# A change to a kernel

A Trainium2 kernel in raw Bass. Each change is traced through the code before it is run; then its result is given, and at the end why.

## The inputs

From the reference program:

~~~python
D_MODEL = 2048
BATCH = 1
SEQ = 256
DEPTH = 1
N_META = 16
BLOCK = 128
PAD = BLOCK - N_META
MIX_W = D_MODEL
GROUP_W = MIX_W // 4
SSM_W = GROUP_W
SSM_H = 16
SSM_G = SSM_W // SSM_H
SSM_P = 64
ML_HEADS = 4
ML_DH = GROUP_W // ML_HEADS
ML_CONV = 4
FX_HEADS = 4
FX_DH = GROUP_W // FX_HEADS
POOL_WINDOWS = (2, 4, 8, 16)
POOL_GW = GROUP_W // len(POOL_WINDOWS)
D_FF = 4 * D_MODEL
EPS = 1e-6
NEG = -1e30
IN_SPLIT = (SSM_W, GROUP_W, GROUP_W, GROUP_W, GROUP_W, ML_HEADS, ML_HEADS, GROUP_W, GROUP_W, GROUP_W, FX_HEADS, GROUP_W)
IN_COLS = sum(IN_SPLIT)
F32 = jnp.float32
_first_inputs = first_inputs
_narrow_inputs = first_inputs
DEPTH_2 = 2
MLA_HEADS = 8
MLA_NOPE_DIM = 128
MLA_ROPE_DIM = 64
MLA_V_DIM = 128
Q_LORA_RANK = 512
KV_LORA_RANK = 256
MLA_WIDTH = MLA_HEADS * MLA_V_DIM
RET_HEADS = 8
RET_QK_DIM = 128
RET_V_DIM = 128
RET_WIDTH = RET_HEADS * RET_V_DIM
RET_CHUNK = 128
MIX_WIDTH = MLA_WIDTH + RET_WIDTH
D_FF_2 = 4 * D_MODEL
Q_BLOCK = 128
def setup_inputs(seed=0):
    out = dict(first_inputs(seed))
    for name, value in second_inputs(seed + 1).items():
        if name != "x":
            out[name + "_2"] = value
    return out
def setup_inputs(seed=0):
    import zlib
    import numpy as np
    out = dict(_drawn_inputs(seed))
    spreads = {}
    factors = {'attn_norm_2': 8.0,
     'q_norm_2': 8.0,
     'kv_norm_2': 8.0,
     'w_uq_2': 4.157,
     'beta_attn_2': 64.0,
     'beta_ret_2': 8.0,
     'mlp_norm_2': 8.0,
     'final_norm_2': 7.726}
    for name, (base, spread) in spreads.items():
        noise = np.random.default_rng([zlib.crc32(name.encode()), seed]).standard_normal(out[name].shape)
        drawn = base * np.exp(spread * noise) if base else spread * noise
        out[name] = __import__('jax').numpy.asarray(drawn.astype(out[name].dtype))
    for name, factor in factors.items():
        out[name] = (out[name] * factor).astype(out[name].dtype)
    return out
~~~

## The kernel

This version passes the check below. Parts that the changes do not touch are left out, as marked.

~~~python
import math
from contextlib import ExitStack
import numpy as np
import concourse.bass as bass
from concourse import mybir
F32 = mybir.dt.float32
F32R = mybir.dt.float32r
I32 = mybir.dt.int32
ALU = mybir.AluOpType
ACT = mybir.ActivationFunctionType
AX = mybir.AxisListType
P = 128
D = 2048
KD = D // P
CHUNKS = D // 512
SEQ = 256
RT = SEQ // P
# ... lines 18 to 31 left out
ST = SSM_G * SSM_P // P
# ... lines 33 to 38 left out
C_Q, C_KV, C_KR, C_RQ, C_RK, C_RV, C_RG = 0, 512, 768, 832, 1856, 2880, 3904
HEADS2 = 8
DN, DR = 128, 64
MLA_SCALE = (DN + DR) ** -0.5
RET_SCALE = 128 ** -0.5
ROPE_BASE = 10000.0
LOG_GAMMA = [math.log1p(-2.0 ** (-5 - h)) for h in range(HEADS2)]
# ... lines 46 to 53 left out
def constants():
# ... lines 55 to 63 left out
    parts = dict(
        ident=np.eye(P),
        eps=np.full((P, 1), EPS),
        mask_mla=np.concatenate([tri, zero, tri], 1),
        mask_fox=np.concatenate([zero[:, :META], tri, zero[:, :META], zero, tri], 1),
        mask_ml=np.concatenate([-tri.T, zero, -tri.T], 1),
        rel=np.where(q >= t, q - t, 1e9),
# ... lines 71 to 73 left out
    at, place = 0, {}
# ... lines 75 to 78 left out
NORM = dict(ss=1, rsr=1, tr=8, trhi=8, xt=8)
STAGES = dict(
    first_norm=dict(ss=1, rsr=1, xn=2, tr=KD, trhi=KD, xt=KD), w_in1=dict(quad=10, tile=18, evA=36),
    w_out=dict(quad=5, done=3), post=dict(sq=RT, ssum=RT, ss=RT, mo0=CHUNKS, mo1=2, resid0=CHUNKS, resid=CHUNKS),
    pre_ffn=NORM, up=dict(quad=16, tile=48, uph=64, upd=64), down=dict(quad=16, sth=64, stl=64, done=RT * CHUNKS - 1),
    col=dict(col=1), pre_attn=NORM, w_in2a=dict(quad=4, evA=4, evD=4, done=RT * CHUNKS - 1),
# ... lines 85 to 91 stand in the diff
PROJECTED = {0: (COL_U, T_U), 2: (COL_FQ, T_FQ), 3: (COL_FQ + 512, T_FK), 4: (COL_FQ + 1024, T_FV),
             5: (COL_MQ, T_MQ), 6: (COL_MQ + 512, T_MK), 7: (COL_PU, T_PU), 8: (COL_MQ + 1024, T_MV),
             9: (COL_MQ + 1536, T_MO)}
LAST = 9
def tiles_before(q):
    return 0 if q == 0 else 4 * (q - 1)
MIX_PANELS = [("mix", 0), ("glu", 0), ("glu", 1), ("mix", 1), ("glu", 2), ("glu", 3)] + [("mix", i) for i in range(2, 16)]
MIX_ORDER = (4, 5, 6, 7, 0, 1, 2, 3)
def mix_bank(r, n):
    return 4 * (n // 2) + 2 * r + n % 2
LAYER = ("col", "pre_attn", "w_in2a", "w_in2b", "w_in2c", "lora_norm", "w_uq", "w_ukv", "rope",
# ... lines 103 to 108 stand in the diff
    def __init__(self):
        self.n = {k: 0 for stage in STAGES.values() for k in stage}
        self.per_layer = {k: sum(STAGES[s].get(k, 0) for s in LAYER) for k in self.n}
    def stage(self, name):
        at = {}
        for k, steps in STAGES[name].items():
# ... lines 115 to 120 left out
    def peek(self, name):
        n = dict(self.n)
        at = self.stage(name)
        self.n = n
        return at
# ... lines 126 to 130 left out
def build(nc, A, out, place, n_const):
    with ExitStack() as ctx:
        def sb(name, shape, dtype=F32):
            return ctx.enter_context(nc.sbuf_tensor(name, shape, dtype))
        raw = sb("raw", [P, 4, 2048])
        whi = sb("whi", [P, 2, 2048], F32R)
        wlo = sb("wlo", [P, 2, 2048], F32R)
# ... lines 138 to 151 left out
        ss = sb("ss", [P, 24])
        ss_parts = ss[:, 16:24]
        rs = sb("rs", [P, 16])
        R_ATTN, R_Q, R_KV, R_MLA, R_FFN, R_POST = 0, 2, 4, 6, 8, 10
        ps = ctx.enter_context(nc.psum_tensor("ps", [P, 8, 512], F32))
        def const(name, rows=P):
            at, n = place[name]
            return cst[0:rows, at:at + n]
        ident = const("ident")
# ... lines 161 to 172 left out
        WORK = 36 * L
# ... lines 174 to 178 left out
        zb = carve(big, WORK + 1024, 2, ST, 32)
# ... lines 180 to 207 left out
        mo = carve(big, 0, RT, D)
        junk = big[:, 4096:6144]
# ... lines 210 to 213 left out
        proj = carve(big, 0, RT, W_IN2)
        qn = carve(big, RT * W_IN2, RT, HEADS2, DN + DR)
        HW = RT * W_IN2 + RT * 1536
        qkT = carve(big, HW, 2, 512)
        soft = carve(big, HW + 1024, 2, 384)
        prob = carve(big, HW + 1792, 2, 384)
        probT = carve(big, HW + 2560, 2, 384)
        kv = carve(under, 4608, RT, HEADS2, 256)
        qrT = carve(small, 0, 2, SEQ)
        krT = carve(small, 512, SEQ)
        decay = carve(small, 768, 2, SEQ)
        hl = sb("hl", [P, 8, 8])
        gstat = carve(small, 1344, 4, 16)
# ... lines 227 to 234 left out
        pos_i = sb("pos_i", [P, RT], I32)
        names = ["raw0", "raw1", "raw2", "raw3", "rawg0", "rawg1", "rawg2", "rawg3",
                 "ar", "bct", "bt", "bu", "bur", "col", "cols", "cpy", "ct", "cv1", "cv2", "dS", "em", "evA",
                 "evD", "evT", "fe", "fin", "fl", "fmix", "fn", "fp", "fsc", "ft", "fv", "fx", "g1", "g2",
                 "g3", "g4", "g5", "gel", "gn", "gsh", "gst", "hi", "hn", "ld_cst", "ld_dt", "dtr", "ld_gain", "ld_gb",
                 "ld_pos", "ld_pw", "ld_rows", "ld_ssm", "ld_x", "ld_xm", "ld_xr", "lo", "mix", "mlx", "msc", "g3f", "fxs", "fxl", "pxs", "pxl", "sxs", "sxl", "mxs", "mxl",
# ... lines 241 to 247 stand in the diff
            return ps[0:rows, bank, at:at + n]
        def chunk_done(at, i):
            return (sig["pan"], at["end"]) if i == at["chunks"] - 1 else (sig["done"], at["done"] + i + 1)
        @block.sync
        def _(sp):
            st = Steps()
            def quad(Q, src, view, first=False):
                for u in range(4):
                    if not first:
                        sp.wait_ge(sig["lo"], 4 * Q + u - 3)
                    sp.dma_start(view(raw[:, u, :]), src(u)).then_inc(sig[f"raw{u}"], 16)
# ... lines 259 to 268 left out
            def tokens(r, loaded):
                sp.dma_start(x[:, r, :], A["x"][0, r * P:(r + 1) * P, :]).then_inc(sig[loaded], 16)
            tokens(0, "ld_x")
            sp.dma_start(xm, A["meta_tokens"]).then_inc(sig["ld_xm"], 16)
            tokens(1, "ld_x1")
            with nc.allow_non_contiguous_dma(reason="vectors"):
                def vector(row, src):
                    t, at = divmod(row, P)
                    sp.dma_start(colrow[t][at:at + src.shape[0], :], src).then_inc(sig["ld_rows2" if t else "ld_rows"], 16)
                rows_of = lambda v: v.rearrange("o (k n) -> (o k) n", n=P)
                sp.dma_start(dt_rows, A["ssm_log_dt"].rearrange("o (j g) -> (o j) g", g=2)).then_inc(sig["ld_dt"], 16)
# ... lines 280 to 318 left out
            for n, (kind, i) in enumerate(MIX_PANELS):
                u = n % 4
                sp.wait_ge(sig["lo"], 4 * Q + n - 3)
                if kind == "mix":
                    kp, c0 = MIX_ORDER[i % 8], i // 8 * 1024
                    sp.dma_start(raw[:, u, :].rearrange("p (k n) -> p k n", k=2),
                                 w[kp * 256:kp * 256 + 256, c0:c0 + 1024].rearrange("(k p) n -> p k n", p=P))\
                        .then_inc(sig[f"raw{u}"], 16)
# ... lines 327 to 338 left out
            for layer in range(DEPTH2):
# ... lines 340 to 355 left out
                Q = st.stage("w_o")["quad"]
                for part, rows0 in ((0, HEADS2 * P), (1, 0)):
                    with sp.Fori(0, 2) as i:
                        quad(Q + 2 * part + i, lambda u: w[bass.ds(i * 512 + rows0 + u * P, P), :], plain(D))
                mlp(of("w_up_2"), of("w_down_2"))
                for name in ("col", "pre_attn", "lora_norm", "rope", "heads", "mixed", "add_o", "pre_ffn",
# ... lines 362 to 373 stand in the diff
            mm, tr = pe.matmul, pe.transpose
            def panel_rows(s, chunks, x_of, start, stop, at=0, bank_of=lambda r, n: 4 * r + n, free=None, done=False):
                parts = ((0, whi), (0, wlo), (1, whi))
                if free or done:
                    order = [(r, n, *pw) for r in range(RT) for n in range(len(chunks)) for pw in parts]
                else:
                    order = [(r, n, *pw) for r in range(RT) for pw in parts for n in range(len(chunks))]
                for r, n, part, w in order:
# ... lines 382 to 387 left out
                    if done and part == 1 and (r, n) != (RT - 1, len(chunks) - 1):
                        last.then_inc(sig["done"], 1)
# ... lines 390 to 392 left out
            def need_panel(Q, u):
                pe.wait_ge(sig["lo"], 4 * Q + u + 1)
            def rows(name, ready=None, free=None, first=0, x_of=xT_of):
                at = st.stage(name)
                chunks = [(n * 512, 512) for n in range(4)]
                for k in range(KD):
# ... lines 399 to 401 left out
                    panel_rows(k % 2, chunks, x_of((first + k) % KD), k == 0, k == KD - 1, free=free if k == 0 else None,
                               done=k == KD - 1).then_inc(sig["pan"], 1)
            def tile_banks(at, tile, ready):
                for b in range(KD // 2):
# ... lines 406 to 409 left out
                    last.then_inc(sig["tr"], 1)
            def keep_busy(n):
                for _ in range(n):
                    mm(psum(0, P), ident, ident, start=True, stop=True)
            def norm(name, resid, mo0=None):
                at = st.stage(name)
                if mo0 is not None:
                    pe.wait_ge(sig["mo0"], mo0 + 1)
# ... lines 418 to 420 left out
                return at
            def tiles_left(at):
                return lambda r, n: pe.wait_ge(sig["xt"], at["xt"] + 4 * r + n + 1)
            def up(norm_at):
                at = st.stage("up")
# ... lines 426 to 432 stand in the diff
                            if u == 0 and wait_tiles:
                                pe.wait_ge(sig["upd"], g4 + j - 7)
                            for kk in range(4):
# ... lines 436 to 441 stand in the diff
                                last = mm(psum(bank + j, SEQ), wlo[:, u % 2, c:c + P], xT[:, k, 0:SEQ],
                                          start=False, stop=k == KD - 1)
                            if u == 3 and j < 3:
                                last.then_inc(sig["tile"], 1)
                        last.then_inc(sig["pan"], 1)
# ... lines 447 to 452 left out
            def down(up_at):
# ... lines 454 to 458 left out
                def four(Q, k4, start, stop):
                    for u in range(4):
                        need_panel(Q, u)
                        pe.wait_ge(sig["stl"], k4 + u + 1)
                        panel_rows(u % 2, chunks, lambda part, r: stage[:, u, part * SEQ + r * P:part * SEQ + (r + 1) * P],
                                   start and u == 0, stop and u == 3, free=left if start and u == 0 else None,
                                   done=stop and u == 3).then_inc(sig["pan"], 1)
# ... lines 466 to 472 left out
            tr(psum(0, P), colrow[0], ident).then_inc(sig["cpy"], 1)
            norm_at = st.stage("first_norm")
            def rows_in(k0, k1):
                for k in range(k0, k1):
                    if k >= 4:
                        pe.wait_ge(sig["xt"], norm_at["xt"] + k - 3)
# ... lines 479 to 482 left out
                    last.then_inc(sig["tr"], 1)
            pe.wait_ge(sig["xmn"], 1)
# ... lines 485 to 674 left out
            def glu_panel(n, j):
# ... lines 676 to 681 left out
                for part in range(2):
                    for kk in range(4):
                        c = kk * 256 + part * P
                        hi, lo = whi[:, s, c:c + P], wlo[:, s, c:c + P]
# ... lines 686 to 740 left out
            for layer in range(DEPTH2):
# ... lines 742 to 753 left out
                def latents():
                    pe.wait_ge(sig["evA"], b["evA"] + 4)
                    pe.wait_ge(sig["evD"], b["evD"] + 4)
                    for n, bank in enumerate(LATENT_BANKS):
# ... lines 758 to 761 left out
                        last.then_inc(sig["tr"], 1)
                for k in range(KD):
# ... lines 764 to 767 left out
                    if k % 2:
                        last.then_inc(sig["pan"], 1)
# ... lines 770 to 772 left out
                def left_by_c(r, n):
                    if r == n == 0:
                        pe.wait_ge(sig["xt"], lora["xt"] + 2)
                    bank = Q_BANKS[r][n]
                    if bank % 4 < 2:
                        copied(c)(r, bank % 4)
                for k in range(4):
                    need_panel(at["quad"], k)
                    panel_rows(k % 2, [(0, 512), (512, 512), (1024, 512)],
                               lambda part, r: stage[:, k, part * SEQ + r * P:part * SEQ + (r + 1) * P],
                               k == 0, k == 3, bank_of=lambda r, n: Q_BANKS[r][n],
                               free=left_by_c if k == 0 else None, done=k == 3).then_inc(sig["pan"], 1)
                evq, at = at, st.stage("w_ukv")
                pe.wait_ge(sig["xt"], lora["xt"] + 3)
                def left_by_q(half):
                    def wait(r, n):
                        bank = 4 * r + 2 * half + n
# ... lines 790 to 792 left out
                for u in range(4):
                    half, k = divmod(u, 2)
                    need_panel(at["quad"], u)
                    panel_rows(u % 2, [(0, 512), (512, 512)], xT_of(k), k == 0, k == 1,
                               bank_of=lambda r, n: 4 * r + 2 * half + n,
                               free=left_by_q(half) if k == 0 else None).then_inc(sig["pan"], 1)
                evk, rope = at, st.stage("rope")
                at = st.stage("heads")
                def head_transposes(i):
                    if i == 0:
                        pe.wait_ge(sig["rope"], rope["rope"] + 1)
                        pe.wait_ge(sig["evA"], evk["evA"] + 2)
# ... lines 805 to 811 stand in the diff
                            q = proj[:, r, C_RQ + h * P:C_RQ + (h + 1) * P]
                            k = proj[:, r, C_RK + h * P:C_RK + (h + 1) * P]
                        else:
                            q, k = qn[:, r, h, 0:DN], kv[:, r, h, 0:DN]
                        tr(psum(i % 2, P, at=r * P), q, ident)
                        last = tr(psum(i % 2, P, at=SEQ + r * P), k, ident)
                    if i >= 8:
                        for r in range(RT):
                            last = tr(psum(6, P, DR, at=r * P), qn[:, r, h, DN:DN + DR], ident)
                        if i == 8:
                            for r in range(RT):
                                last = tr(psum(6, P, DR, at=SEQ + r * P), proj[:, r, C_KR:C_KR + DR], ident)
# ... lines 824 to 829 stand in the diff
                        pe.wait_ge(sig["dS"], at["dS"] + i - 1)
                    t = qkT[:, i % 2, :]
                    bank = 2 + i % 2
                    if i < 8:
                        mm(psum(bank, SEQ), t[:, SEQ:SEQ + P], t[:, 0:SEQ], start=True, stop=True)
                        last = mm(psum(bank, P, at=SEQ), t[:, SEQ + P:2 * SEQ], t[:, P:SEQ], start=True, stop=True)
# ... lines 836 to 841 left out
                    last.then_inc(sig["sc"], 1)
                def prob_transposes(i):
                    m = i - 8
                    pe.wait_ge(sig["pr"], at["pr"] + m + 1)
                    if m >= 2:
                        pe.wait_ge(sig["pt"], at["pt"] + m - 1)
                    for b in range(3):
                        last = tr(psum(4 + i % 2, P, at=b * P), prob[:, i % 2, b * P:(b + 1) * P], ident)
                    last.then_inc(sig["xp"], 1)
                def head_values(i):
                    h = i % 8
                    if i < 8:
                        pe.wait_ge(sig["dS"], at["dS"] + i + 1)
                        p = soft[:, i % 2, :]
                        v = [proj[:, r, C_RV + h * P:C_RV + (h + 1) * P] for r in range(RT)]
                    else:
# ... lines 858 to 864 stand in the diff
                    mm(psum(7, P), p[:, 0:P], v[0], start=True, stop=True)
                    mm(psum(7, P, at=P), p[:, P:SEQ], v[0], start=True, stop=False)
                    mm(psum(7, P, at=P), p[:, SEQ:384], v[1], start=False, stop=True).then_inc(sig["vv"], 1)
                for step in range(16 + 4):
                    if step < 16:
                        head_transposes(step)
                    if 1 <= step < 17:
# ... lines 872 to 877 stand in the diff
                        head_values(step - 4)
                at = st.stage("mixed")
                def mixer(b):
                    if b == 0:
                        pe.wait_ge(sig["ret"], at["ret"] + 1)
                    if b == 4:
                        pe.wait_ge(sig["mla"], at["mla"] + 1)
                tile_banks(at, lambda k, r: qn[:, r, k - 8, 0:DN] if k >= 8 else
                           proj[:, r, C_RQ + k * P:C_RQ + (k + 1) * P], mixer)
                rows("w_o", free=tiles_left(at), first=8)
# ... lines 888 to 892 left out
        def _(act):
            st = Steps()
            fn = act.activation
            def split(Q, u, width, used=True):
                act.wait_ge(sig[f"raw{u}"], 16 * (Q + 1))
                if used:
                    act.wait_ge(sig["pan"], 4 * Q + u - 1)
                act.copy(whi[:, u % 2, 0:width], raw[:, u, 0:width]).then_inc(sig["hi"], 1)
# ... lines 901 to 925 left out
            def norm(name, gains, at_big, col):
                at = st.stage(name)
                def square(r):
                    fn(big[:, at_big + r * D:at_big + (r + 1) * D], x[:, r, :], ACT.Square,
                       accum_out=ss[:, col + r:col + r + 1])
# ... lines 931 to 940 left out
                Q, t0, u0 = at["quad"], at["tile"], at["upd"]
# ... lines 942 to 969 left out
            def square_chunks(r, chunks, bank_of, scale, done=None):
                for i, n in enumerate(chunks):
                    if done is not None:
                        act.wait_ge(*chunk_done(done, len(chunks) * r + i))
                    last = fn(mo[:, r, n * 512:(n + 1) * 512], psum(bank_of(r, n)), ACT.Square, scale=scale,
                              accum_out=ss_parts[:, 4 * r + n:4 * r + n + 1])
# ... lines 976 to 1045 left out
            def fox_exp(h):
                act.wait_ge(sig["fp"], h + 1)
                for r, (c0, c1) in enumerate(((0, META + P), (META + P, 416))):
                    last = fn(fox_p[:, c0:c1], fox_p[:, c0:c1], ACT.Exp, scale=DH ** -0.5, bias=hl[:, h, r:r + 1],
                              accum_out=hl[:, h, 2 + r:3 + r])
# ... lines 1051 to 1195 left out
            for layer in range(DEPTH2):
# ... lines 1197 to 1213 left out
                def latent_squares():
                    act.wait_ge(sig["evD"], a["evD"] + 2)
                    act.wait_ge(sig["evA"], a["evA"] + 2)
                    for r in range(RT):
                        fn(spare[:, 512 * r:512 * r + 512], proj[:, r, C_Q:C_KV], ACT.Square,
                           accum_out=ss[:, R_Q + r:R_Q + r + 1])
                        fn(spare[:, 1024 + 256 * r:1280 + 256 * r], proj[:, r, C_KV:C_KR], ACT.Square,
                           accum_out=ss[:, R_KV + r:R_KV + r + 1])
                lora = dict(st.peek("lora_norm"))
                def latent_scales():
                    act.drain()
                    fn(rs[:, R_Q:R_Q + RT], ss[:, R_Q:R_Q + RT], ACT.Sqrt, scale=1.0 / (C_KV - C_Q), bias=eps)
                    fn(rs[:, R_KV:R_KV + RT], ss[:, R_KV:R_KV + RT], ACT.Sqrt, scale=1.0 / (C_KR - C_KV), bias=eps)\
                        .then_inc(sig["ss"], 1)
                def latents_hi(banks, place):
                    for n in banks:
                        act.wait_ge(sig["tr"], lora["tr"] + n + 1)
# ... lines 1231 to 1241 left out
                def c_rows():
                    rows_of(c, proj[:, 0, 4096:W_IN2], width)
                    act.wait_ge(sig["pan"], 4 * c["quad"] + 8)
# ... lines 1245 to 1249 left out
                for r in range(RT):
                    fn(proj[:, r, C_RG:W_IN2], proj[:, r, C_RG:W_IN2], ACT.Silu)
                def q_rows():
                    act.wait_ge(sig["rsr"], lora["rsr"] + 1)
                    flat = qn[:, 0, :, :].rearrange("p h n -> p (h n)")
                    for bank in Q_LEAVE[0]:
                        n = Q_BANKS[0].index(bank)
# ... lines 1257 to 1265 stand in the diff
                           psum(2 * half + n), ACT.Copy, scale=rs[:, R_KV:R_KV + 1]).then_inc(sig["evA"], 1)
                st.stage("rope")
                at = st.stage("heads")
                mixed, w_o = st.peek("mixed"), st.peek("w_o")
                def transposed(i):
# ... lines 1271 to 1324 stand in the diff
                    fn(rs[:, R_MLA:R_MLA + RT], ss[:, R_MLA:R_MLA + RT], ACT.Sqrt, scale=1.0 / (HEADS2 * DN), bias=eps)\
                        .then_inc(sig["mx"], 1)
                    norm_hi(mixed, lcol[:, V_BETA:V_BETA + KD], first=8)
                quad(at["quad"], D, {1: mixed_hi}, begun=1)
                with act.Fori(1, 4) as i:
                    quad(at["quad"] + i, D)
# ... lines 1331 to 1339 left out
            for half in range(2):
                act.wait_ge(sig["xf"], 2 * half + 2)
                c = slice(half * 1024, half * 1024 + 1024)
                last = fn(big[:, 4096 + half * 1024:5120 + half * 1024], x[:, 0, c], ACT.Square,
                          accum_out=ss_parts[:, half:half + 1])
            last.then_inc(sig["sq"], 1)
            for i, (c0, c1) in enumerate(((0, 1024), (1024, 1536), (1536, 2048))):
                act.wait_ge(sig["resid"], last_resid + c1 // 512)
                last = fn(big[:, 6144 + c0:6144 + c1], x[:, 1, c0:c1], ACT.Square, accum_out=ss_parts[:, 4 + i:5 + i])
            last.then_inc(sig["sq"], 1)
            act.wait_ge(sig["ssum"], st.n["ssum"] + 1)
            fn(rs[:, 0:RT], ss[:, 0:RT], ACT.Sqrt, scale=1.0 / D, bias=eps).then_inc(sig["ss"], 1)
            act.wait_ge(sig["rsr"], st.n["rsr"] + 1)
            for half in range(2):
# ... lines 1354 to 1359 stand in the diff
            tt, ts, stt, copy = dve.tensor_tensor, dve.tensor_scalar, dve.scalar_tensor_tensor, dve.tensor_copy
            MUL, ADD, SUB = ALU.mult, ALU.add, ALU.subtract
            def split(Q, u, width):
                dve.wait_ge(sig["hi"], 4 * Q + u + 1)
                tt(wlo[:, u % 2, 0:width], raw[:, u, 0:width], whi[:, u % 2, 0:width].bitcast(F32), SUB).then_inc(sig["lo"], 1)
# ... lines 1365 to 1382 left out
            def norm_lo(at, gains, first=0, banks=range(KD // 2)):
                for b in banks:
# ... lines 1385 to 1389 left out
                    last.then_inc(sig["xt"], 1)
            def norm(name, gains, col, power, product, extra=None, pool_lo=False):
                at, Q = st.stage(name), st.peek(product)["quad"]
                def scales():
                    dve.wait_ge(sig["ss"], at["ss"] + 1)
# ... lines 1395 to 1399 left out
                    last.then_inc(sig["rsr"], 1)
# ... lines 1401 to 1409 left out
            def up(then, extra={}):
                at = st.stage("up")
                Q, h0 = at["quad"], at["uph"]
# ... lines 1413 to 1510 left out
            pr = lambda i: prm[:, i, :]
# ... lines 1512 to 1831 left out
            for layer in range(DEPTH2):
# ... lines 1833 to 1837 left out
                def banks_to(dst, width, done, first, scale):
                    for n, c0 in enumerate(range(0, width, 512)):
                        w = min(512, width - c0)
                        dve.wait_ge(*chunk_done(done, first + n))
                        ts(dst[:, c0:c0 + w], psum(4 + n, w), scale, None, MUL).then_inc(sig["evD"], 1)
# ... lines 1843 to 1845 left out
                def latent_scales():
                    dve.wait_ge(sig["ss"], lora["ss"] + 1)
                    for col in (R_Q, R_KV):
                        last = dve.reciprocal(rs[:, col:col + RT], rs[:, col:col + RT])
                    last.then_inc(sig["rsr"], 1)
                def latents_lo(banks, place):
                    for n in banks:
# ... lines 1853 to 1857 left out
                        last.then_inc(sig["xt"], 1)
# ... lines 1859 to 1865 left out
                def c_rows():
                    banks_to(proj[:, 1, 4096:W_IN2], width, c, 2, scale)
                    dve.wait_ge(sig["pan"], 4 * c["quad"] + 8)
# ... lines 1869 to 1871 left out
                def q_rows():
                    flat = qn[:, 1, :, :].rearrange("p h n -> p (h n)")
                    for bank in Q_LEAVE[1]:
                        n = Q_BANKS[1].index(bank)
                        dve.wait_ge(*chunk_done(q, 3 + n))
                        ts(flat[:, n * 512:(n + 1) * 512], psum(bank), rs[:, R_Q + 1:R_Q + 2], None, MUL).then_inc(sig["evD"], 1)
                k = st.stage("w_ukv")
                quad(k["quad"], 1024, {1: q_rows})
                for half in range(2):
                    dve.wait_ge(sig["pan"], 4 * k["quad"] + 2 * half + 2)
                    for n in range(2):
                        ts(kv[:, 1, 4 * half + 2 * n:4 * half + 2 * n + 2, :].rearrange("p h n -> p (h n)"),
                           psum(4 + 2 * half + n), rs[:, R_KV + 1:R_KV + 2], None, MUL).then_inc(sig["evD"], 1)
# ... lines 1885 to 1890 stand in the diff
                    bank = 2 + i % 2
                    s_ = soft[:, i % 2, :]
                    if i >= 2:
                        if i < 10:
                            dve.wait_ge(sig["vv"], at["vv"] + i - 1)
                        else:
                            dve.wait_ge(sig["pr"], at["pr"] + m - 1)
                    if i < 8:
# ... lines 1899 to 1911 stand in the diff
                    if m >= 2:
# ... lines 1913 to 1930 stand in the diff
                dve.drain()
                for r in range(RT):
                    last = ts(qn[:, r, :, 0:DN], qn[:, r, :, 0:DN], rs[:, R_MLA + r:R_MLA + r + 1], None, MUL)
                last.then_inc(sig["mla"], 1)
                quad(at["quad"], D, {1: lambda: norm_lo(mixed, lcol[:, V_BETA:V_BETA + KD], first=8)}, begun=1)
# ... lines 1936 to 1941 left out
            dve.wait_ge(sig["sq"], st.n["sq"] + 1)
            dve.tensor_reduce(ss[:, 0:1], ss_parts[:, 0:2], AX.X, ADD)
            dve.wait_ge(sig["sq"], st.n["sq"] + 2)
            dve.tensor_reduce(ss[:, 1:2], ss_parts[:, 4:7], AX.X, ADD).then_inc(sig["ssum"], 1)
            dve.wait_ge(sig["ss"], st.n["ss"] + 1)
            dve.reciprocal(rs[:, 0:RT], rs[:, 0:RT]).then_inc(sig["rsr"], 1)
            dve.wait_ge(sig["ld_gain"], 48)
            dve.drain()
            for n in range(CHUNKS):
                c = slice(n * 512, (n + 1) * 512)
                stt(mo[:, 1, c], x[:, 1, c], rs[:, 1:2], gain[:, c], MUL, MUL).then_inc(sig["fin1"], 1)
        @block.gpsimd
        def _(pool):
            st = Steps()
            tt, ts = pool.tensor_tensor, pool.tensor_scalar
            MUL, ADD, SUB = ALU.mult, ALU.add, ALU.subtract
            with nc.allow_non_contiguous_dma(reason="vectors and small blocks"):
# ... lines 1959 to 1969 left out
                pool.memset(Ct, 0.0).then_inc(sig["zeros"], 1)
                pool.dma_start(cst[:, first:n_const], A["constants"][:, first:n_const]).then_inc(sig["ld_cst2"], 16)
# ... lines 1972 to 2083 left out
                for layer in range(DEPTH2):
# ... lines 2085 to 2096 left out
                    rope, heads, mixed = st.stage("rope"), st.stage("heads"), st.stage("mixed")
# ... lines 2098 to 2112 left out
                    ret = proj[:, :, C_RQ:C_RK].rearrange("p r (h n) -> p r h n", h=HEADS2)
                    sq = proj[:, :, C_RV:C_RG].rearrange("p r (h n) -> p r h n", h=HEADS2)
# ... lines 2115 to 2185 left out
~~~

## The check

Each version is built for the chip and then run in the instruction-level simulator with its race detector on. The run must end, and the outputs must be finite and agree with the reference within bounds. A version can fail by a data race, a semaphore race, a deadlock, NaN or inf, wrong values, a read of memory that it has not written, or a refusal by the build. The simulator fills memory that was never written with NaN and refuses most reads of bytes that still belong to an earlier tile. The race detector takes semaphore waits and drains, with what follows from them, as order. Queue order serves between TensorE's matmuls and transposes, except in the row-tile case below; on another engine it does not order a compute instruction's write after an earlier compute instruction's read, whatever the distance. It also counts as data races, when nothing orders them, two engines on one PSUM bank and 32-partition quadrant, reads included; two matmuls from different row tiles of one tiling mode into one bank and quadrant; and two Pool instructions in which different Q7 cores both read or both write the same 16 partitions, the cores being counted from each operand's start partition. A wait on an engine's compute instruction covers its earlier compute instructions. Most reads of SBUF or PSUM bytes last written under another tensor's name are refused, padding included.

## Change 1, to the kernel above

~~~diff
--- before.py
+++ after.py
@@ -85,7 +85,7 @@
     w_in2b=dict(quad=4, evA=4, evD=4, done=RT * CHUNKS - 1), w_in2c=dict(quad=2, evA=2, evD=2, done=RT * 2 - 1),
     lora_norm=dict(ss=1, rsr=1, tr=3, trhi=3, xt=3), w_uq=dict(quad=1, evA=3, evD=3, done=RT * 3 - 1),
     w_ukv=dict(quad=1, evA=4, evD=4), rope=dict(rope=2),
-    heads=dict(tT=16, evT=16, sc=16, wr=8, dS=16, nb=8, pr=8, xp=8, pt=8, vv=16, oo=16),
+    heads=dict(tT=16, evT=16, sc=16, wr=8, dS=16, nb=8, pr=8, xp=8, pt=8, vv=16, oo=13, evR=8, oq=8),
     mixed=dict(gn=1, gsq=1, grc=1, ret=1, msum=1, mx=1, mla=1, tr=8, trhi=8, xt=8), w_o=dict(quad=4, done=RT * CHUNKS - 1),
     add_o=dict(resid=CHUNKS), add_ffn=dict(resid=CHUNKS))
 U_STAGE, GATE_STAGE = 0, 1
@@ -103,6 +103,8 @@
          "heads", "mixed", "w_o", "add_o", "pre_ffn", "up", "down", "add_ffn")
 FIRST_BANKS, LAST_BANKS = range(0, 4), range(4, 8)
 LATENT_BANKS = (2, 3, 7)
+BUSY = (6, 8, 8)
+SQUARED = ((0, 2), (2, 4), (4, 6), (6, 7), (7, 8))
 Q_BANKS = ((2, 3, 0), (6, 4, 5))
 Q_LEAVE = ((0, 2, 3), (4, 5, 6))
 class Steps:
@@ -241,7 +243,7 @@
                  "msq", "mst", "mtr", "mx", "nb", "nh", "nv", "oo", "pan", "pl", "pm", "pr", "prm_a", "prm_b",
                  "pt", "pw", "resid", "rope", "rot", "rota", "sc", "sg", "sm", "ss", "st_out", "sth", "stl",
                  "tT", "tr", "trhi", "upd", "uph", "vev", "vtr", "vv", "wm", "wr", "xn", "xp",
-                 "xt", "gsq", "grc", "ret", "msum", "mla", "done", "rsr", "tile", "sq", "ssum", "yps", "yst", "yt", "prm_c", "s5rot", "yev", "ld_x1", "ld_cst2", "evG", "ld_rows2", "zeros", "cpy2", "rawh0", "rawh1", "rawh2", "rawh3", "xmn", "mo0", "mo1", "resid0", "zb", "zs", "xf", "fin0", "fin1"]
+                 "xt", "gsq", "grc", "ret", "msum", "mla", "done", "rsr", "tile", "sq", "ssum", "yps", "yst", "yt", "prm_c", "s5rot", "yev", "ld_x1", "ld_cst2", "evG", "ld_rows2", "zeros", "cpy2", "rawh0", "rawh1", "rawh2", "rawh3", "xmn", "mo0", "mo1", "resid0", "zb", "zs", "xf", "fin0", "fin1", "evR", "oq"]
         sig = {n: ctx.enter_context(nc.semaphore(n)) for n in names}
         block = ctx.enter_context(nc.Block())
         def psum(bank, n=512, rows=P, at=0):
@@ -362,12 +364,12 @@
                              "add_ffn"):
                     st.stage(name)
                 st.leave()
-            leaves = (("fin", 1, 0, 0, 1024), ("fin1", 2, 1, 0, 1024), ("fin", 2, 0, 1024, 2048),
+            leaves = (("fin", 1, 0, 0, 1024), ("fin1", 2, 1, 0, 1024),
                       ("fin1", 3, 1, 1024, 1536), ("fin1", 4, 1, 1536, 2048))
             for ready, count, r, c0, c1 in leaves:
                 sp.wait_ge(sig[ready], count)
                 sp.dma_start(out[0, r * P:(r + 1) * P, c0:c1], mo[:, r, c0:c1]).then_inc(sig["st_out"], 16)
-            sp.wait_ge(sig["st_out"], 16 * len(leaves))
+            sp.wait_ge(sig["st_out"], 16 * (len(leaves) + 1))
         @block.tensor
         def _(pe):
             st = Steps()
@@ -426,7 +428,7 @@
                 Q = at["quad"]
                 def group(Q, g4, bank, wait_tiles, first=False):
                     for u in range(4):
-                        need_panel(Q, u)
+                        pe.wait_ge(sig["hi"], 4 * Q + u + 1)
                         for j in range(4):
                             if first:
                                 pe.wait_ge(sig["xt"], norm_at["xt"] + max(2 * u + 2, j + 1))
@@ -436,6 +438,8 @@
                                 k = 4 * u + kk
                                 c = kk * 512 + j * P
                                 mm(psum(bank + j), whi[:, u % 2, c:c + P], xT[:, k, :], start=k == 0, stop=False)
+                        need_panel(Q, u)
+                        for j in range(4):
                             for kk in range(4):
                                 k = 4 * u + kk
                                 c = kk * 512 + j * P
@@ -805,7 +809,9 @@
                     if i == 8:
                         pe.wait_ge(sig["rope"], rope["rope"] + 2)
                     if i >= 2:
-                        pe.wait_ge(sig["evT"], at["evT"] + (i if i >= 8 else i - 1))
+                        pe.wait_ge(sig["evT"], at["evT"] + i - 1)
+                    if i >= 9:
+                        pe.wait_ge(sig["evR"], at["evR"] + i - 8)
                     h = i % 8
                     for r in range(RT):
                         if i < 8:
@@ -824,6 +830,8 @@
                     last.then_inc(sig["tT"], 1)
                 def head_scores(i):
                     pe.wait_ge(sig["evT"], at["evT"] + i + 1)
+                    if i >= 8:
+                        pe.wait_ge(sig["evR"], at["evR"] + i - 7)
                     if i == 0:
                         pe.wait_ge(sig["evA"], evk["evA"] + 4)
                     if i >= 2:
@@ -858,7 +866,9 @@
                         pe.wait_ge(sig["pt"], at["pt"] + i - 8 + 1)
                         p = probT[:, i % 2, :]
                         v = [kv[:, r, h, DN:2 * DN] for r in range(RT)]
-                    if i:
+                    if i >= 9:
+                        pe.wait_ge(sig["oq"], at["oq"] + i - 8)
+                    elif i:
                         pe.wait_ge(sig["oo"], at["oo"] + i)
                     else:
                         pe.wait_ge(sig["evD"], evk["evD"] + 4)
@@ -872,6 +882,8 @@
                         head_scores(step - 1)
                     if 2 <= step < 10:
                         head_values(step - 2)
+                    if step >= 17:
+                        keep_busy(BUSY[step - 17])
                     if 11 <= step < 19:
                         prob_transposes(step - 3)
                     if 12 <= step:
@@ -1257,9 +1269,17 @@
                         act.wait_ge(*chunk_done(q, n))
                         fn(flat[:, n * 512:(n + 1) * 512], psum(bank), ACT.Copy, scale=rs[:, R_Q:R_Q + 1])\
                             .then_inc(sig["evA"], 1)
+                heads = st.peek("heads")
+                def decays(i):
+                    if i >= 2:
+                        act.wait_ge(sig["dS"], heads["dS"] + i - 1)
+                    fn(decay[:, i % 2, :], const("rel"), ACT.Exp, scale=LOG_GAMMA[i]).then_inc(sig["wr"], 1)
                 k = st.stage("w_ukv")
                 quad(k["quad"], 1024, {1: q_rows})
                 for half in range(2):
+                    if half:
+                        decays(0)
+                        decays(1)
                     act.wait_ge(sig["pan"], 4 * k["quad"] + 2 * half + 2)
                     for n in range(2):
                         fn(kv[:, 0, 4 * half + 2 * n:4 * half + 2 * n + 2, :].rearrange("p h n -> p (h n)"),
@@ -1271,54 +1291,53 @@
                     act.wait_ge(sig["tT"], at["tT"] + i + 1)
                     if i >= 2:
                         act.wait_ge(sig["sc"], at["sc"] + i - 1)
-                    last = act.copy(qkT[:, i % 2, :], psum(i % 2))
-                    if i >= 8:
-                        last = act.copy(qrT[0:DR, i % 2, :], psum(6, SEQ, DR))
-                    if i == 8:
-                        last = act.copy(krT[0:DR, :], psum(6, SEQ, DR, at=SEQ))
-                    last.then_inc(sig["evT"], 1)
-                def decays(i):
-                    if i >= 2:
-                        act.wait_ge(sig["dS"], at["dS"] + i - 1)
-                    fn(decay[:, i % 2, :], const("rel"), ACT.Exp, scale=LOG_GAMMA[i]).then_inc(sig["wr"], 1)
+                    act.copy(qkT[:, i % 2, :], psum(i % 2)).then_inc(sig["evT"], 1)
+                def hi_quarter(q):
+                    if q == 0:
+                        act.wait_ge(sig["raw0"], 16 * (w_o["quad"] + 1))
+                        act.wait_ge(sig["pan"], 4 * w_o["quad"] - 1)
+                    c = slice(q * 512, (q + 1) * 512)
+                    last = act.copy(whi[:, 0, c], raw[:, 0, c])
+                    if q == 3:
+                        last.then_inc(sig["hi"], 1)
                 def softmax(i):
                     m = i - 8
                     act.wait_ge(sig["nb"], at["nb"] + m + 1)
                     if m >= 2:
                         act.wait_ge(sig["xp"], at["xp"] + m - 1)
                     for r, (c0, c1) in enumerate(((0, P), (P, 384))):
-                        last = fn(prob[:, i % 2, c0:c1], soft[:, i % 2, c0:c1], ACT.Exp, scale=MLA_SCALE,
+                        last = fn(prob[:, i % 2, c0:c1], soft[:, i % 2, c0:c1], ACT.Exp, scale=-1.0,
                                   bias=hl[:, m, r:r + 1], accum_out=hl[:, m, 2 + r:3 + r])
                     last.then_inc(sig["pr"], 1)
                 def head_out(i):
-                    h = i % 8
                     act.wait_ge(sig["vv"], at["vv"] + i + 1)
                     o = psum(7, SEQ).rearrange("p (r n) -> p r n", r=RT)
-                    if i < 8:
-                        last = act.copy(proj[:, :, C_RQ + h * P:C_RQ + (h + 1) * P], o)
-                    else:
-                        act.wait_ge(sig["pt"], at["pt"] + i - 8 + 1)
-                        for r in range(RT):
-                            fn(proj[:, r, C_RK + h * P:C_RK + (h + 1) * P], o[:, r, :], ACT.Square,
-                               scale=hl[:, h, 4 + r:5 + r], accum_out=gstat[:, 3, 8 * r + h:8 * r + h + 1])
-                            last = fn(qn[:, r, h, 0:DN], o[:, r, :], ACT.Copy, scale=hl[:, h, 4 + r:5 + r])
+                    act.copy(proj[:, :, C_RQ + i * P:C_RQ + (i + 1) * P], o).then_inc(sig["oo"], 1)
+                def mla_squares(g):
+                    h0, h1 = SQUARED[g]
+                    act.wait_ge(sig["oq"], at["oq"] + h1)
+                    for r in range(RT):
+                        junk = proj[:, r, C_RK + h0 * P:C_RK + h1 * P].rearrange("p (h n) -> p h n", h=h1 - h0)
+                        last = fn(junk, qn[:, r, h0:h1, 0:DN], ACT.Square, accum_out=gstat[:, 3, 8 * r + g:8 * r + g + 1])
                     last.then_inc(sig["oo"], 1)
                 for step in range(16 + 4):
                     if step < 16:
                         transposed(step)
-                    if 1 <= step < 9:
+                    if 3 <= step < 9:
                         decays(step - 1)
                     if 2 <= step < 10:
                         head_out(step - 2)
+                    if 2 <= step < 6:
+                        hi_quarter(step - 2)
                     if 10 <= step < 18:
                         softmax(step - 2)
-                    if 12 <= step:
-                        head_out(step - 4)
-                    if step == 16:
+                    if step == 17:
                         act.wait_ge(sig["gn"], mixed["gn"] + 1)
                         fn(gstat[:, 2, :], gstat[:, 1, :], ACT.Sqrt, scale=1.0 / P, bias=eps).then_inc(sig["gsq"], 1)
-                    if step == 18:
-                        split(w_o["quad"], 0, D)
+                    if step in (14, 16, 18):
+                        mla_squares((step - 14) // 2)
+                mla_squares(3)
+                mla_squares(4)
                 mixed, at = st.stage("mixed"), st.stage("w_o")
                 def mixed_hi():
                     act.wait_ge(sig["msum"], mixed["msum"] + 1)
@@ -1354,6 +1373,8 @@
                 act.wait_ge(sig["fin0"], 2 * half + 2)
                 c = slice(half * 1024, half * 1024 + 1024)
                 fn(mo[:, 0, c], mo[:, 0, c], ACT.Copy, scale=rs[:, 0:1]).then_inc(sig["fin"], 1)
+            act.wait_ge(sig["fin"], 2)
+            act.dma_start(out[0, 0:P, 1024:2048], mo[:, 0, 1024:2048]).then_inc(sig["st_out"], 16)
         @block.vector
         def _(dve):
             st = Steps()
@@ -1885,6 +1906,19 @@
                 st.stage("rope")
                 at = st.stage("heads")
                 mixed = st.peek("mixed")
+                def rope_rows(i):
+                    dve.wait_ge(sig["tT"], at["tT"] + i + 1)
+                    last = copy(qrT[0:DR, i % 2, :], psum(6, SEQ, DR))
+                    if i == 8:
+                        last = copy(krT[0:DR, :], psum(6, SEQ, DR, at=SEQ))
+                    last.then_inc(sig["evR"], 1)
+                def normalised(i):
+                    h = i - 8
+                    dve.drain()
+                    dve.wait_ge(sig["vv"], at["vv"] + i + 1)
+                    for r in range(RT):
+                        last = ts(qn[:, r, h, 0:DN], psum(7, P, at=r * P), hl[:, h, 4 + r:5 + r], None, MUL)
+                    last.then_inc(sig["oq"], 1)
                 def scores(i):
                     m = i - 8
                     dve.wait_ge(sig["sc"], at["sc"] + i + 1)
@@ -1899,13 +1933,16 @@
                         dve.wait_ge(sig["wr"], at["wr"] + i + 1)
                         stt(s_[:, 0:SEQ], psum(bank, SEQ), RET_SCALE, decay[:, i % 2, :], MUL, MUL)
                         stt(s_[:, SEQ:384], psum(bank, P, at=SEQ), RET_SCALE, decay[:, i % 2, 0:P], MUL, MUL).then_inc(sig["dS"], 1)
+                        if i == 7:
+                            rope_rows(8)
                     else:
-                        tt(s_, psum(bank, 384), const("mask_mla"), ADD).then_inc(sig["dS"], 1)
+                        stt(s_, psum(bank, 384), -MLA_SCALE, const("mask_mla"), MUL, SUB).then_inc(sig["dS"], 1)
+                        if i < 15:
+                            rope_rows(i + 1)
                         dve.drain()
                         for r, (c0, c1) in enumerate(((0, P), (P, 384))):
-                            dve.tensor_reduce(hl[:, m, 6 + r:7 + r], s_[:, c0:c1], AX.X, ALU.max)
-                        dve.drain()
-                        ts(hl[:, m, 0:RT], hl[:, m, 6:6 + RT], -MLA_SCALE, None, MUL).then_inc(sig["nb"], 1)
+                            last = dve.tensor_reduce(hl[:, m, r:r + 1], s_[:, c0:c1], AX.X, ALU.min)
+                        last.then_inc(sig["nb"], 1)
                 def weights(i):
                     m = i - 8
                     dve.wait_ge(sig["xp"], at["xp"] + m + 1)
@@ -1913,18 +1950,29 @@
                         dve.wait_ge(sig["vv"], at["vv"] + i - 1)
                     dve.reciprocal(hl[:, m, 4:4 + RT], hl[:, m, 2:2 + RT])
                     copy(probT[:, i % 2, :], psum(4 + i % 2, 384)).then_inc(sig["pt"], 1)
+                w_o = st.peek("w_o")
+                def lo_quarter(q):
+                    if q == 0:
+                        dve.wait_ge(sig["hi"], 4 * w_o["quad"] + 1)
+                    c = slice(q * 512, (q + 1) * 512)
+                    last = tt(wlo[:, 0, c], raw[:, 0, c], whi[:, 0, c].bitcast(F32), SUB)
+                    if q == 3:
+                        last.then_inc(sig["lo"], 1)
                 for step in range(16 + 4):
                     if 1 <= step < 17:
                         scores(step - 1)
+                    if 5 <= step < 9:
+                        lo_quarter(step - 5)
                     if 11 <= step < 19:
                         weights(step - 3)
-                    if step == 17:
+                    if 12 <= step:
+                        normalised(step - 4)
+                    if step == 18:
                         dve.wait_ge(sig["gsq"], mixed["gsq"] + 1)
                         dve.reciprocal(gstat[:, 2, :], gstat[:, 2, :]).then_inc(sig["grc"], 1)
                 mixed, heads, at = st.stage("mixed"), at, st.stage("w_o")
-                split(at["quad"], 0, D)
-                dve.wait_ge(sig["oo"], heads["oo"] + 16)
-                dve.tensor_reduce(ss[:, R_MLA:R_MLA + RT], gstat[:, 3, :].rearrange("p (r h) -> p r h", r=RT), AX.X, ADD)\
+                dve.wait_ge(sig["oo"], heads["oo"] + 13)
+                dve.tensor_reduce(ss[:, R_MLA:R_MLA + RT], gstat[:, 3, :].rearrange("p (r h) -> p r h", r=RT)[:, :, 0:len(SQUARED)], AX.X, ADD)\
                     .then_inc(sig["msum"], 1)
                 dve.wait_ge(sig["mx"], mixed["mx"] + 1)
                 dve.reciprocal(rs[:, R_MLA:R_MLA + RT], rs[:, R_MLA:R_MLA + RT])
~~~

### Trace

1. Hunks in order.
- STAGES `heads`: `oo` 16→13, new `evR=8`, `oq=8`. New tuples `BUSY`, `SQUARED`; two semaphores.
- sync: one output leaf dropped, final count `16 * (len(leaves) + 1)`.
- PE `up`: whi matmuls gated by `hi`, then wlo matmuls by `lo`.
- PE heads: waits split between `evT`, `evR`, `oq`; `keep_busy` on bank 0 at steps 17 to 19.
- ACT: `decays(0)`, `decays(1)` moved into w_ukv; bank 6 copies removed; first w_o panel split in quarters at steps 2 to 5; softmax scale -1; MLA head output replaced by `mla_squares`; gsq moved from step 16 to 17; an output DMA on ACT.
- DVE: `rope_rows` (bank 6), `normalised` (bank 7), negated scores with min, `lo_quarter`, grc at step 18, shorter final reduce.

2. Counters. `oo`: head_out runs for steps 2..9, 8 increments, then five `mla_squares`, total 13; DVE waits `heads["oo"] + 13`. `evR`: rope_rows(8) after scores(7), then rope_rows(9..15) from i=8..14, total 8. `oq`: normalised(8..15), total 8. `wr`: two early plus decays(2..7) at steps 3..8, total 8. `dS` keeps 16. `Steps` builds `self.n` from STAGES, so the new keys carry across layers. Pool's waits on `oo` are in left-out lines; the first eight increments keep their meaning, but a Pool wait above 13 could not be seen.

3. Output DMAs. Sync issues four and ACT one, 80 in total; the wait is 16*5 = 80, which only all of them reach. ACT waits `fin` ≥ 2, its own two increments, before reading `mo[:, 0, 1024:2048]`. The Trainium skill's DMA page allows plain DMAs from ACT. Closed.

4. `up`. Does PE read whi before it is written? `hi` ≥ 4Q+u+1 is the same count DVE's `split` uses before reading whi, so it marks panel u. wlo follows `need_panel`, that is `lo`. Can whi or wlo be overwritten early? ACT waits `pan` ≥ 4Q+u-1, and `pan` comes on the last wlo matmul of the panel. Accumulation: for u=0, j=0..3 each start their own bank at k=0, and wlo adds with start=False. Separate banks mean no flag clearing across groups. For u=3 the `tile` increments sit on the wlo loop's last matmul per j<3, `pan` on j=3. The `upd` wait g4+j-7 looks only to earlier groups, so waiting for all four j first adds no cycle.

5. Early decays. `heads = st.peek("heads")` is taken before w_ukv and rope, neither of which has `dS` or `wr`, so bases agree. decays(0) and (1) have no wait in their layer: in layer 1 the previous reads by scores(6), (7) were long since followed by `dS` and the whole MLP chain. decays(2) at ACT step 3 waits `dS` ≥ 1, scores(0), which needs only `wr` ≥ 1. Does something else live in `small[768:1280]` during w_ukv? The definitions that might overlap, and Pool's rope temporaries, are left out; the printed lines show none.

6. w_o panel 0 early. hi_quarter(0) waits `raw0` ≥ 16(Q+1) and `pan` ≥ 4Q-1, exactly the old `split` waits at u=0. whi[:,0] was last read by w_ukv's u=2 panel, index 4Q-2, covered. `hi` rises at q=3, ACT step 5. DVE step 5: scores(4) waits `wr` ≥ 5, given by decays(4) earlier in ACT step 5; then lo_quarter(0) waits `hi`. ACT step 5 needs `dS` ≥ 3 and `vv` ≥ 4, both from earlier DVE and PE steps. No cycle. wlo[:,0] is free by the same `pan`, through `hi`. `lo` rises once at q=3, and sync may then reload raw0, all four quarter reads being covered by that increment.

7. Bank 6. head_transposes(8) writes bank 6 after head_values(0) waited `evD` +4, so w_ukv's evacuations are done. i=9 waits `evR` ≥ 1 = rope_rows(8); i=15 waits 7 = rope_rows(14). rope_rows(i+1) waits `tT` ≥ i+2, and PE issues head_transposes(i+1) before head_scores(i), so DVE does not wait for something behind itself. Overwriting qrT: rope_rows(10) sits in scores(9), after `sc` ≥ 10, so head_scores(8) has finished reading slot 0. head_scores(8) waits `evR` ≥ 1 for qrT and krT. For i=8, `evT` ≥ 7 covers bank 0's reader transposed(6). Sound.

8. Scores. `stt(s_, psum, -MLA_SCALE, mask, MUL, SUB)` gives -scale·s - mask, so masked cells become about +1e30. min is minus the row maximum. ACT computes exp(-s_ + min) = exp(scale·s + mask - max), the same softmax. One PSUM input and one SBUF input is legal. Drain stands between the write and the reduces; `nb` on the second reduce covers the first. soft reuse at i=10 waits `pr` ≥ 1, and softmax(8) had waited `nb`, which also orders DVE's own reduce reads.

9. normalised. weights(i) writes `hl[:, m, 4:6]` at step i+3; normalised(i) drains at step i+4 before using it as pointer scalar. The VectorE page warns that such a read is stale when it directly follows the write with no wait; the drain is the first statement. Bank 7: head_values(8) takes the `elif i` arm, `oo` ≥ 8, ACT's last read; i=9 waits `oq` ≥ 1; i=15 waits 7. No two engines hold bank 7 together. Writing `qn[:, r, h, 0:DN]` after `vv` i+1 follows PE's transpose of that q.

10. mla_squares. g=0 at ACT step 14 waits `oq` ≥ 2, normalised(9), DVE step 13, whose needs are PE step 13 and ACT step 12 or less. g=1 at 16 waits 4 (DVE step 15); g=2 at 18 waits 6 (step 17); g=3, 4 after the loop wait 7, 8. Their junk columns are retention k columns whose transposes finished long before. Accumulators fill columns 0..4 of each eight, and the reduce takes `0:len(SQUARED)` = 0:5, so no unwritten column enters. gsq at ACT step 17 precedes DVE's wait at step 18, while DVE step 17 does not depend on it. The in-place multiply by 1/rms follows `oo` 13, through it every normalised write.

11. keep_busy. Bank 0's last reader is transposed(14); head_scores(15) at PE step 16 waited `evT` ≥ 16. Later bank 0 writes in `mixed` are TensorE's own, in queue order. `hl[:, m, 6:8]` merely loses its users in `scores`.

12. No fault appears in the printed lines. The riskiest new access is DVE's bank 7 read in `normalised` against the next head's matmul, closed by `pe.wait_ge(sig["oq"], at["oq"] + i - 8)`. What remains open is the unseen Pool use of `oo` and of `small` during w_ukv: the first would deadlock, the second would race. The forecast is a pass.

Verdict before the run: it passes the check (chance of passing: 83 in 100).

### Result

The version passed the check. It also gave the right result on a Trainium2 chip.

## Why change 1 passed

A near version failed with a data race:

~~~text
PsumBankConflict: PSUM bank conflict (core 0): DVE READ(ps) and the earlier PE WRITE(ps) both use PSUM bank 6, partitions 0-31, and nothing orders them: the earlier instruction is PE instruction #7371 and engine DVE is only synchronized with PE instructions through #7362.
Prior Instruction I-6194 :  PE Matmult out=[dt.float32@ps_set+3200:[[4096, 64], [1, 128]]] in=[dt.float32@cst_set:[[2177, 128], [1, 128]], dt.float32@big_set+11904:[[16384, 128], [1, 64]]] start_tensor_calc=True stop_tensor_calc=True is_transpose=True tile_size=(128, 64) tile_position=(0, 0)  update:S[tT]++1
[cut]
~~~

From that version to this one (the hunks that bear on the fault; 6 others are left out):

~~~diff
--- before.py
+++ after.py
@@ -811,5 +812,5 @@
                         pe.wait_ge(sig["evT"], at["evT"] + i - 1)
                     if i >= 9:
-                        pe.wait_ge(sig["evR"], at["evR"] + max(1, i - 9))
+                        pe.wait_ge(sig["evR"], at["evR"] + i - 8)
                     h = i % 8
                     for r in range(RT):
@@ -823,5 +824,5 @@
                     if i >= 8:
                         for r in range(RT):
-                            last = tr(psum(6, P, DR, at=SEQ * (i % 2) + r * P), qn[:, r, h, DN:DN + DR], ident)
+                            last = tr(psum(6, P, DR, at=r * P), qn[:, r, h, DN:DN + DR], ident)
                         if i == 8:
                             for r in range(RT):
@@ -1907,5 +1909,5 @@
                 def rope_rows(i):
                     dve.wait_ge(sig["tT"], at["tT"] + i + 1)
-                    last = copy(qrT[0:DR, i % 2, :], psum(6, SEQ, DR, at=SEQ * (i % 2)))
+                    last = copy(qrT[0:DR, i % 2, :], psum(6, SEQ, DR))
                     if i == 8:
                         last = copy(krT[0:DR, :], psum(6, SEQ, DR, at=SEQ))
~~~

The easiest break is bank 6. PE writes each rope transpose there, and DVE reads it in `rope_rows`, so the two engines alternate on one bank. The line that keeps them apart is `pe.wait_ge(sig["evR"], at["evR"] + i - 8)`: `head_transposes(9)` needs one evacuation and `head_transposes(15)` needs seven, so every earlier read has ended.

The near version put odd heads in the other half of the bank, with `at=SEQ * (i % 2) + r * P`, and waited only for `max(1, i - 9)`. Its message shows a PE transpose at `ps_set+3200`. That is 6*512 + 128, so bank 6, r = 1, even half, with the `tT` increment. The `qn` source offset 11904 points to h = 2, i = 10. That transpose waited for `evR` 1 only, so the DVE read is likely `rope_rows(9)`. Disjoint columns did not help: the message counts by bank and partitions, and the Trainium skill's PSUM page says two engines on one bank and quadrant collide whatever the address. The passing version waits for 2 there and uses one half. In the other direction, `dve.wait_ge(sig["tT"], at["tT"] + i + 1)` holds the read behind the write, and the next write needs that read's own `evR`.

The trace in hindsight. The forecast was right. Step 7 decided it: it ran the `evR` counts at i = 9 and 15 and closed bank 6, where the near version failed. Step 12 ranked bank 7 riskier.

Step 5 is false in "scores(0), which needs only `wr` ≥ 1": `scores(0)` also waits for `sc` ≥ 1 through `dve.wait_ge(sig["sc"], at["sc"] + i + 1)`. No cycle follows. Step 6 is false in "both from earlier DVE and PE steps": `vv` ≥ 4 comes from `head_values(3)`, which PE issues in step 5 itself. Its conclusion stands, since PE step 5 needs only ACT and DVE steps up to 4.

Steps 2, 5 and 12 left open Pool's waits on `oo` and the uses of `small` during w_ukv, both in left-out lines. The pass settles these for the check: no deadlock on `oo` and no reported race on `decay`. The chip's right result is a separate observation.

To carry over. When evacuation of a PSUM bank moves to another engine, check that each new matmul or transpose waits for the reader's latest evacuation of that bank in the same partition quadrants; alternating column halves of one bank does not permit a wait that lags by one.
